# A change to a kernel

A Trainium2 kernel in raw Bass. Each change is traced through the code before it is run; then its result is given, and at the end why.

## The inputs

From the reference program:

~~~python
D_MODEL = 1024
BATCH = 1
SEQ = 512
DEPTH = 1
HEAD_DIM = 64
N_META = 16
BLOCK_Q = 128
PAD = BLOCK_Q - N_META
SEG_BLOCKS = 8
SUB = 64
RWKV_HEADS = 6
SB_HEADS = 5
FOX_HEADS = 5
RWKV_W = RWKV_HEADS * HEAD_DIM
SB_W = SB_HEADS * HEAD_DIM
FOX_W = FOX_HEADS * HEAD_DIM
DECAY_RANK = 64
ICLR_RANK = 64
N_BRANCH = 3
SHIFT_W = 3 * RWKV_W + DECAY_RANK + ICLR_RANK
REST_W = 3 * SB_W + 3 * FOX_W + FOX_HEADS + N_BRANCH * D_MODEL
D_IN = SHIFT_W + REST_W
N_GROUPS = 4
EXPERTS_PER_GROUP = 4
N_EXPERTS = N_GROUPS * EXPERTS_PER_GROUP
TOP_K = 2
D_EXPERT = 256
NORM_EPS = 1e-6
RWKV_LN_EPS = 64e-5
NEG_INF = -1e30
kernel_name = "hybrid_rwkv7_stickbreak_fox_hiermoe"
~~~

The reference program's inputs, by name, type and shape:

~~~text
x: float32 [1, 512, 1024]
meta_tokens: float32 [16, 1024]
norm1_g: float32 [1, 1024]
w_in: float32 [1, 1024, 6277]
rwkv_mu: float32 [1, 1280]
rwkv_w_up: float32 [1, 64, 384]
rwkv_w0: float32 [1, 384]
rwkv_a_up: float32 [1, 64, 384]
rwkv_a0: float32 [1, 384]
rwkv_k_k: float32 [1, 6, 64]
rwkv_k_a: float32 [1, 6, 64]
rwkv_r_k: float32 [1, 6, 64]
rwkv_ln_g: float32 [1, 384]
rwkv_ln_b: float32 [1, 384]
fox_f_b: float32 [1, 5]
fox_q_g: float32 [1, 64]
fox_k_g: float32 [1, 64]
w_p_rwkv: float32 [1, 384, 1024]
w_p_sb: float32 [1, 320, 1024]
w_p_fox: float32 [1, 320, 1024]
w_out: float32 [1, 1024, 1024]
norm2_g: float32 [1, 1024]
moe_wg: float32 [1, 1024, 4]
moe_bg: float32 [1, 4]
moe_we: float32 [1, 1024, 16]
moe_be: float32 [1, 16]
moe_w_gate: float32 [1, 16, 1024, 256]
moe_w_up: float32 [1, 16, 1024, 256]
moe_w_down: float32 [1, 16, 256, 1024]
~~~

## The kernel

This version passes the check below. Parts that the changes do not touch are left out, as marked.

~~~python
from contextlib import ExitStack
import concourse.bass as bass
from concourse import mybir
F32 = mybir.dt.float32
U32 = mybir.dt.uint32
I32 = mybir.dt.int32
ALU = mybir.AluOpType
ACT = mybir.ActivationFunctionType
AX = mybir.AxisListType.X
P = 128
D = 1024
DC = D // P
META = 16
SEQ = 512
L = META + SEQ
HALF = L // 2
NT = SEQ // P
HD = 64
RH, SH, FH = 6, 5, 5
RW, SW, FW = RH * HD, SH * HD, FH * HD
RC = RW // P
SHIFT_W = 3 * RW + 2 * HD
SC = SHIFT_W // P
# ... lines 24 to 35 left out
CH = 64
# ... lines 37 to 44 left out
LN_EPS = 64e-5
DECAY = 0.6065306597126334
NEG = -1e30
EARLY_GATES = 5
# ... lines 49 to 69 left out
    for e, last in LOADS:
# ... lines 71 to 74 left out
PLAN = weight_slots()
SLOT_OF = {e: s for e, s, _ in PLAN}
# ... lines 77 to 92 stand in the diff
                 wp_r, wp_s, wp_f, w_out, g2, wg, bg, we, be, m_gate, m_up, m_down, out):
    n2_dram = nc.dram_tensor("n2_rows", [SEQ, D], F32, kind="Internal").ap()
    f_dram = nc.dram_tensor("forget_rows", [FH, L], F32, kind="Internal").ap()
    with ExitStack() as ctx:
        def sb(name, shape, dt=F32):
            return ctx.enter_context(nc.sbuf_tensor(name, shape, dt))
        sems = {}
        def sem(name):
            if name not in sems:
                sems[name] = ctx.enter_context(nc.semaphore(name))
            return sems[name]
        ctx.enter_context(nc.allow_non_contiguous_dma("small parameter vectors"))
        ps = ctx.enter_context(nc.psum_tensor("ps", [P, 8, 512], F32))
        psf = ps[:].rearrange("p b n -> p (b n)")
        ident = sb("ident", [P, P])
# ... lines 108 to 116 stand in the diff
        lev_st = sb("lev_st", [P, 6, CH], U32)
        reset = sb("reset", [P, L])
# ... lines 119 to 134 left out
        stat = sb("stat", [P, 16])
        f_min = sb("f_min", [P, 4])
        f_sum = sb("f_sum", [P, 4])
        f_inv = sb("f_inv", [P, 2])
        h = sb("h", [P, NT, D])
        yT_all = sb("yT_all", [P, 9, SEQ])
        yT = [yT_all[:, 3 * i:3 * i + 3, :] for i in range(3)]
# ... lines 142 to 144 left out
        def carve(shape, dt=F32, start=None):
            if start is not None:
                at[0] = start
            n = 1
            for s in shape:
                n *= s
            v = arena[:, at[0]:at[0] + n]
            at[0] += n
            assert at[0] <= ARENA, at[0]
            if len(shape) == 2:
                v = v.rearrange("p (a b) -> p a b", a=shape[0])
            if len(shape) == 3:
                v = v.rearrange("p (a b c) -> p a b c", a=shape[0], b=shape[1])
            return v
        U = carve([SC, L + 1])
        QK = carve([10, L])
        QKV_flat = arena[:, SC * (L + 1):]
        V = carve([5, 2 * SW])
        flog = carve([5, FH])
        nT = carve([DC, L])
        base = at[0]
        At = carve([RC, L], start=base)
        Rt, Bt, Kt = carve([RC, L]), carve([RC, L]), carve([RC, L])
# ... lines 168 to 192 left out
        norm_rs = [tmp_shift[:, 1, :], arena[:, ta_at + DC * RING_W:ta_at + DC * RING_W + L]]
        assert DC * RING_W + L <= 2 * RC * L
# ... lines 195 to 213 stand in the diff
        gates_hi = carve([3 * DC - GATES_H - GATES_LO, SEQ])
        gates_lo = carve([GATES_LO, SEQ], start=0)
# ... lines 216 to 279 left out
        for i, (_, cols) in enumerate(pieces):
# ... lines 281 to 308 left out
        out_bank = lambda t, k: (2 if t == 0 else 4) + k
        def qchunk(kind, i, part):
# ... lines 311 to 320 stand in the diff
            def done(ins, s=chain):
                count[s] = count.get(s, 0) + 1
                ins.then_inc(sem(s), 1)
                eng.wait_ge(sem(s), count[s])
            return done
        @block.sync
        def _(sp):
# ... lines 328 to 338 left out
            par = sem("params_in")
            for dst, src in ((muc, mu.rearrange("(c p) -> p c", p=P)),
# ... lines 341 to 345 left out
                sp.dma_start(dst, src).then_inc(par, 16)
            for i in range(1, RING):
                load_piece(i)
            par = sem("g1_in")
            sp.wait_ge(par, 16)
            swapped = lambda z, i: z.rearrange("(c h p) -> h p c", h=2, p=HD)[1 - i]
            for dst, src in ((lgc[0:64], swapped(ln_g, 0)), (lgc[64:128], swapped(ln_g, 1)), (lbc[0:64], swapped(ln_b, 0)), (lbc[64:128], swapped(ln_b, 1)),
# ... lines 353 to 360 left out
                sp.dma_start(dst, src).then_inc(par, 16)
# ... lines 362 to 378 left out
            sp.wait_ge(sem("fill_psum"), 1 + last_group(N_SHIFT + 2))
            for n in range(EARLY_GATES):
# ... lines 381 to 387 stand in the diff
            for dc in range(DC):
                if dc == 1:
# ... lines 390 to 394 left out
                for i in range(2):
                    sp.dma_start(wpr[dc % 2][64 * i:64 * i + 64, 0:3, :], wp_r[:, cs].rearrange("(c h p) n -> h p c n", h=2, p=HD)[1 - i]).then_inc(s, 16)
                for b, w in ((1, wp_s), (2, wp_f)):
                    sp.dma_start(wpr[dc % 2][:, 3 * b:3 * b + 2, :], w[0:256, cs].rearrange("(c p) n -> p c n", p=P)).then_inc(s, 16)
                    lo = 64 * (b - 1)
                    sp.dma_start(wpr[dc % 2][lo:lo + 64, 3 * b + 2, :], w[256:320, cs]).then_inc(s, 16)
                if dc == 4:
                    sp.wait_ge(sem("proj_used"), GATES_H)
                    for t in range(NT):
# ... lines 404 to 411 stand in the diff
                sp.dma_start(w1[s][:, 0, :, :], m_gate[e, :, :].rearrange("(p c) n -> p c n", c=DC)).then_inc(sem(f"moe_w{s}"), 16)
                sp.dma_start(w1[s][:, 1, :, :], m_up[e, :, :].rearrange("(p c) n -> p c n", c=DC)).then_inc(sem(f"moe_w{s}"), 16)
            def expert_out(i):
                e, s, _ = PLAN[i]
# ... lines 416 to 464 left out
        def _(pool):
            done = follow(pool, "pool_chain")
            g = nc.gpsimd
            def masked(ap, fill_in, op, pattern, base_, mult, fill=0.0):
                done(g.memset(ap, fill_in))
                done(g.affine_select(out=ap, in_=ap, pattern=pattern, compare_op=op, fill=fill, base=base_,
                                     channel_multiplier=mult))
            done(g.memset(ident[:], 1.0))
# ... lines 473 to 487 stand in the diff
            done(g.memset(reset[:, 0:1], 0.0))
            done(g.memset(reset[:, META:L:CH], 0.0), "consts_ready")
# ... lines 490 to 505 left out
            done(g.iota(iota_f[:], [[1, P]], base=0, channel_multiplier=0, allow_small_or_imprecise_dtypes=True))
            done(g.iota(iota_row[:], [[1, NE]], base=0, channel_multiplier=0, allow_small_or_imprecise_dtypes=True))
# ... lines 508 to 519 stand in the diff
                q = slice(0, P) if m < 4 else slice(64, P)
                z = QK[q, 4 + m, :]
# ... lines 522 to 528 left out
            pool.wait_ge(sem("fcum_ready"), 1)
            g.dma_start(f_dram[:, :], fcum[0:FH, :]).then_inc(sem("f_rows"), 16)
            pool.wait_ge(sem("f_rows"), 16)
# ... lines 532 to 550 stand in the diff
            def sums_in(src, ids, s):
                g.indirect_dma_start(out=so_far[:, s, :], out_offset=None, in_=src[:, :],
                                     in_offset=bass.IndirectOffsetOnAxis(ap=ids, axis=0)).then_inc(sem(f"sum_in{s}"), 16)
            def final_rows(col, s):
                g.indirect_dma_start(out=out[:, :], out_offset=bass.IndirectOffsetOnAxis(ap=dest[:, col:col + 1], axis=0),
                                     in_=yo[s], in_offset=None, bounds_check=SEQ - 1, oob_is_err=False).then_inc(sem(f"y_out{s}"), 16)
            def rows_back(col, s):
                g.indirect_dma_start(out=out[:, :], out_offset=bass.IndirectOffsetOnAxis(ap=dest[:, col:col + 1], axis=0),
                                     in_=yo[s], in_offset=None, bounds_check=SEQ - 1, oob_is_err=False, compute_op=ALU.add).then_inc(sem(f"y_out{s}"), 16)
# ... lines 560 to 603 left out
        def _(act):
# ... lines 605 to 634 left out
            def group_out():
                f = out_n[0]
                out_n[0] += 1
                _, kind, j, i = groups[f]
# ... lines 639 to 670 left out
            for n, j in enumerate(chunk_at):
# ... lines 672 to 687 left out
                if n == 7:
                    act.wait_ge(sem("cum_ready"), RC)
# ... lines 690 to 753 left out
            for c in range(RC):
                act.wait_ge(sem("var_ready"), c + 1)
# ... lines 756 to 758 left out
            done(a.activation(fl[:, 0:20], fl[:, 0:20], ACT.Exp, scale=-1.0))
            done(a.activation(fl[0:16, 20:25], fl[0:16, 20:25], ACT.Exp, scale=-1.0))
# ... lines 761 to 805 stand in the diff
                done(a.activation(gate(n), gate(n), ACT.Sigmoid), "gate_ready")
            done(a.activation(stat[:, 8:9], stat[:, 0:1], ACT.Copy), "act_phase")
# ... lines 808 to 831 left out
            def hidden_T(t, s, slot_free):
# ... lines 833 to 835 left out
                a.activation(hT[:, s, :, :].rearrange("p c n -> p (c n)"), ps[:, 3, 0:2 * P], ACT.Copy).then_inc(sem("hT_ready"), 1)
# ... lines 837 to 841 left out
            def y_low(t, s, col, stores):
# ... lines 843 to 845 left out
                a.activation(yo[s][:, 0:512], ps[:, 4, :], ACT.Copy, scale=coef[:, col:col + 1]).then_inc(sem("y_low"), 1)
# ... lines 847 to 862 left out
        def _(dve):
            v = nc.vector
            done = follow(dve, "dve_chain")
            ts, tt, stt = v.tensor_scalar, v.tensor_tensor, v.scalar_tensor_tensor
# ... lines 867 to 893 left out
            r_, k_, v_ = U[:, 0:3, 1:], U[:, 3:6, 1:], U[:, 6:9, 1:]
# ... lines 895 to 906 left out
                done(v.tensor_tensor_scan(tc_[:, c, :], reset[:], ta[:, c, :], 0.0, ALU.mult, ALU.add), "cum_ready")
# ... lines 908 to 915 left out
            dve.wait_ge(sem("consts_ready"), 1)
# ... lines 917 to 950 left out
            def gate_logits(n):
                dve.wait_ge(sem("gate_psum"), n + 1)
                done(v.tensor_copy(gate(n), ps[:, gate_bank(n), :]), "gate_out")
            dve.wait_ge(sem("g1_in"), PARAMS_B)
            done(tt(rw[:], rw[:], g2c.rearrange("p (c a) -> p c a", a=1).broadcast_to([P, DC, NG + NE]), ALU.mult))
            dve.wait_ge(sem("consts_ready"), 2)
# ... lines 957 to 1010 left out
            done(tt(flog[0:16, 4, :], flog[0:16, 4, :], fb[0:16, :], ALU.add), "f_pre")
            dve.wait_ge(sem("act_phase"), 2)
# ... lines 1013 to 1025 stand in the diff
                    done(tt(y_, y_, var, ALU.mult))
                    done(ts(y_, y_, lgc[:, c - 1:c], lbc[:, c - 1:c], ALU.mult, ALU.add))
                    done(tt(y_, y_, tc_[:, c - 1, META:], ALU.add))
                    if c < RC:
# ... lines 1030 to 1118 stand in the diff
                    dve.wait_ge(sem("gate_ready"), n + 1)
                    dve.wait_ge(sem("proj_psum"), n + 1)
# ... lines 1121 to 1125 left out
            def residual(t, k):
# ... lines 1127 to 1129 left out
                cols = slice(512 * k, 512 * k + 512)
# ... lines 1131 to 1217 left out
            def y_final(t, s, ss, col):
                for k, landed_, s_ in ((0, "down_low", "y_low"), (1, "down_psum", "y_high")):
                    dve.wait_ge(sem(landed_), t + 1)
                    cols = slice(512 * k, 512 * k + 512)
# ... lines 1222 to 1288 left out
        def _(pe):
            mm = nc.tensor.matmul
            tr = nc.tensor.transpose
# ... lines 1292 to 1351 left out
            for i in range(N_SHIFT):
                if i >= 1:
                    pe.wait_ge(slot_sem(i), landed[i])
                for j in range(2):
# ... lines 1356 to 1361 left out
                    if n == 5:
                        pe.wait_ge(sem("consts_ready"), 1)
# ... lines 1364 to 1368 left out
            def qkv_products():
                for f, (i, kind, j, k) in enumerate(groups):
# ... lines 1371 to 1377 left out
                    for c in range(DC):
                        if kind == "tail":
                            k0, r = KT[k]
# ... lines 1381 to 1386 left out
                        else:
                            nw = pieces[i][1][0][1]
                            k0, r = KT[k]
# ... lines 1390 to 1397 left out
            def gate_products():
                for n in range(3 * DC):
                    pe.wait_ge(sem(f"tile_in{n % 4}"), 16 * (n // 4 + 2))
                    if n >= 2:
                        pe.wait_ge(sem("gate_out"), n - 1)
# ... lines 1403 to 1408 left out
            def fill(count):
                for _ in range(count):
                    next(gate_steps, None)
# ... lines 1412 to 1416 left out
            pe.wait_ge(sem("act_phase"), 1)
            pe.wait_ge(sem("dve_phase"), 1)
            pe.wait_ge(sem("head_out"), 2 * RC)
            pe.wait_ge(sem("fill_out"), 2)
            pe.wait_ge(sem("consts_ready"), 2)
            quads = [slice(0, 64), slice(64, 128)]
            half = lambda q, n=CH: slice(CH * q, CH * q + n)
            def meta_units(bank, w, lhs, rhs, m, k=CH, start=True, stop=True):
                for p in range(RC):
                    for q in range(2):
                        ins = mm(ps[half(q, m), bank, p * w:(p + 1) * w], lhs(half(q, k), p), rhs(half(q, k), p), start=start, stop=stop, skip_group_check=not (start and stop))
                return ins
            mfill = dict(META_FILL)
            mrow = lambda z, n: (lambda q, p: z[q, p, 0:n])
            mid = lambda q, p: ident2[q, :]
# ... lines 1432 to 1438 stand in the diff
            msq = lambda z: mrow(z, META)
            for lv in range(1, 4):
# ... lines 1441 to 1444 left out
                meta_units(4, META, msq(mNT), msq(mT), META, META).then_inc(sem("H_psum"), 1)
# ... lines 1446 to 1449 left out
                meta_units(0, META, msq(mH), msq(mTT), META, META).then_inc(sem("G_psum"), 1)
# ... lines 1451 to 1453 left out
            meta_units(5, CH, msq(mTT), mrow(mAKV, CH), META, META).then_inc(sem("w2_psum"), 1)
# ... lines 1455 to 1472 left out
            idq = lambda r, c: ident2[r, :]
# ... lines 1474 to 1480 left out
            for p in range(RC):
                cm = lambda z: (lambda r, c: z[r, p, META + c * CH:META + (c + 1) * CH])
                um = lambda z: (lambda r, c: z[r, c, :])
                vsrc = lambda r, c: U[r, 6 + p, 1 + META + c * CH:1 + META + (c + 1) * CH]
# ... lines 1485 to 1488 left out
                side_by_side((7, cm(At), cm(Bt), 0, 0), (0, cm(Bt), cm(At), 0, 1)).then_inc(sem("n_psum"), 1)
                if p >= 1:
                    pe.wait_ge(sem("affine_ready"), 3 * p)
# ... lines 1492 to 1498 stand in the diff
                    pe.wait_ge(sem("T_ready"), 4 + 6 * p + lv)
                    side_by_side((5, um(NTm), um(Tm), 0, 1), (7, *extra[lv - 1], 0, 0)).then_inc(sem("H_psum"), 1)
# ... lines 1501 to 1517 left out
                side_by_side((5, um(TTm), um(AtT), 1, 0), (7, cm(Bt), idq, 0, 0)).then_inc(sem("w1_psum"), 1)
# ... lines 1519 to 1533 left out
            for c in range(NCH):
                for p in range(RC):
# ... lines 1536 to 1542 left out
                    for q in range(2):
                        ins = mm(ps[half(1 - q), 5 + p, c * CH:(c + 1) * CH], state[half(q), :], body(Rt, p)[half(q), c, :], start=True, stop=True)
# ... lines 1545 to 1621 stand in the diff
                        pe.wait_ge(sem("tail_scores"), gi + 1)
                    ins = mm(psf[:, o + k0:o + k1], QK[q64, cq, qs], QK[q64, ck, k0:k1], start=True, stop=True)
# ... lines 1624 to 1652 stand in the diff
            for dc in range(DC):
                pe.wait_ge(sem(f"late{dc % 2}"), LATE_IN + 16 * 6 * (dc // 2 + 1))
                bank = lambda b: (0, 1, 2, 3, 4, 5)[(n + b) % 6]
                for b in range(3):
# ... lines 1657 to 1663 stand in the diff
                        ins.then_inc(sem("proj_psum"), 1)
                for k in range(2):
                    for b in (1, 2):
                        rs = slice(64 * (b - 1), 64 * b)
                        cols = slice(256 * k, 256 * k + 256)
# ... lines 1669 to 1837 left out
~~~

## The check

Each version is built for the chip and then run in the instruction-level simulator with its race detector on. The run must end, and the outputs must be finite and agree with the reference within bounds. A version can fail by a data race, a semaphore race, a deadlock, NaN or inf, wrong values, a read of memory that it has not written, or a refusal by the build. The simulator fills memory that was never written with NaN and refuses most reads of bytes that still belong to an earlier tile.

## Change 1, to the kernel above

~~~diff
--- before.py
+++ after.py
@@ -77,16 +77,15 @@
 TURN_OF = {e: 1 + sum(z == s for _, z, _ in PLAN[:i]) for i, (e, s, _) in enumerate(PLAN)}
 SLOT0_LOADS = sum(s == 0 for _, s, _ in PLAN)
 KT = [(128 * i, min(128, L - 128 * i)) for i in range(5)]
-SB_GROUPS = [(0, 1), (2, 3), (4,)]
-SB_N = [min(SEQ, L - k0) for k0, _ in KT]
-SB_COL = (0, 0, 0, SB_N[2], SB_N[2] + SB_N[3])
-SB_W = (SB_N[0], SB_N[1], SB_N[2] + SB_N[3] + SB_N[4])
-SB_FILL = ((12, 6, 6, 8), (12, 6, 6, 8), (6, 3, 3, 4))
-FOX_GROUPS = [(0, 1), (2, 3), (4,)]
+SB, FOX = "sb", "fox"
+GROUPS = [((SB, 0), (SB, 1)), ((SB, 2), (SB, 3)), ((SB, 4), (FOX, 4)), ((FOX, 0), (FOX, 1)), ((FOX, 2), (FOX, 3))]
+SB_UNITS, FOX_FIRST = 3 * NT, 2 * NT
 FOX_N = [META + P * (i + 1) for i in range(NT)]
 FOX_AT = [sum(FOX_N[:i]) for i in range(NT + 1)]
-FOX_FILL = ((2, 3, 2), (2, 3, 2), (1, 2, 1))
-FOX_UNITS = [(g, i) for g in range(len(FOX_GROUPS)) for i in range(NT)]
+UNIT_FILL = ((2, 3, 1), (2, 4, 2), (3, 4, 2), (2, 4, 1))
+UNITS = [(g, i) for g in range(len(GROUPS)) for i in range(NT)]
+NU = len(UNITS)
+heads_of = lambda u, kind: [(j, hh) for j, (k_, hh) in enumerate(GROUPS[UNITS[u][0]]) if k_ == kind]
 GATES_H = 8
 GATES_LO = 10
 def hybrid_layer(nc, x, meta, g1, w_in, mu, w_up, w0, a_up, a0, k_k, k_a, r_k, ln_g, ln_b, f_b, q_g, k_g,
@@ -108,9 +107,8 @@
         ones = sb("ones", [P, P])
         head_ones = sb("head_ones", [P, P])
         tri_lt = sb("tri_lt", [P, P])
-        tri_sb = sb("tri_sb", [P, P])
-        neg_ones = sb("neg_ones", [P, P])
         ident2 = sb("ident2", [P, CH])
+        centre2 = sb("centre2", [P, CH])
         strict_st = sb("strict_st", [P, CH])
         incl_st = sb("incl_st", [P, CH])
         lev_ts = sb("lev_ts", [P, 6, CH], U32)
@@ -195,19 +193,9 @@
         mask_tmp = yT[0][:, 0, 0:6 * CH].rearrange("p (a b) -> p a b", a=6)
         fbias = carve([FH, FOX_AT[NT]], start=base)
         fcum = carve([L])
-        s_a = carve([2, 2 * SEQ])
-        carve([64])
-        key_tile = carve([4 * sum(SB_W)])
-        starts = [2 * sum(SB_W[:b]) for b in range(4)]
-        s_b = [key_tile[:, starts[b]:starts[b + 1]].rearrange("p (j n) -> p j n", j=2) for b in range(3)]
-        s_c = [key_tile[:, starts[3] + starts[b]:starts[3] + starts[b + 1]].rearrange("p (j n) -> p j n", j=2) for b in range(3)]
-        of_tile = lambda z, i: z[min(i, 2)][0:KT[i][1], :, SB_COL[i]:SB_COL[i] + SB_N[i]]
-        p_f = key_tile[:, 0:4 * L].rearrange("p (a j n) -> p a j n", a=2, j=2)
-        pT = key_tile[:, 4 * L:4 * L + 4 * 5 * P].rearrange("p (a j k n) -> p a j k n", a=2, j=2, k=5)
-        assert 4 * L + 4 * 5 * P <= 4 * sum(SB_W)
-        later_flat = yT[2].rearrange("p a n -> p (a n)")
-        later_0 = later_flat[:, 0:2 * SB_N[1]].rearrange("p (j n) -> p j n", j=2)
-        later_1 = later_flat[:, 2 * SB_N[1]:2 * SB_N[1] + 2 * SB_N[2]].rearrange("p (j n) -> p j n", j=2)
+        s_e = carve([2, 2 * L]).rearrange("p a (j n) -> p a j n", j=2)
+        p_f = carve([2, 2 * L]).rearrange("p a (j n) -> p a j n", j=2)
+        pT = carve([4, 5 * P]).rearrange("p (a j) (k n) -> p a j k n", a=2, k=5)
         gate_w = carve([4, DC, P])
         early_w = yT_all[:, 3:9, :].rearrange("p a n -> p (a n)").rearrange("p (s c n) -> p s c n", s=EARLY_SLOTS, c=DC)
         weights_of_gate = lambda n: early_w[:, n % EARLY_SLOTS, :, :] if n < EARLY_GATES else gate_w[:, (n + 1) % 4, :, :]
@@ -311,10 +299,13 @@
             if i < 4:
                 return {"sb": 0, "fox": 4}[kind] + 2 * part + i // 2, 64 * (i % 2)
             return 8 + part, {"sb": 0, "fox": 64}[kind]
-        def sticks(b, nh):
-            return ps[:, 2 * b:2 * b + nh, 0:SB_W[b]]
-        def stick(i, j):
-            return ps[0:KT[i][1], 2 * min(i, 2) + j, SB_COL[i]:SB_COL[i] + SB_N[i]]
+        def scores_of(u, j0, nh):
+            n = FOX_N[UNITS[u][1]]
+            stride = 512 if n <= 512 else n
+            o = 1536 * (u % 2) + stride * j0
+            return psf[:, o:o + nh * stride].rearrange("p (j n) -> p j n", j=nh)[:, :, 0:n]
+        def weights_of(u, j0, nh):
+            return p_f[:, u % 2, j0:j0 + nh, 0:FOX_N[UNITS[u][1]]]
         block = ctx.enter_context(nc.Block())
         def follow(eng, chain):
             count = {}
@@ -381,7 +372,7 @@
                 gate_weights(n)
             sp.wait_ge(sem("dve_phase"), 2)
             sp.wait_ge(sem("act_phase"), 2)
-            sp.wait_ge(sem("ln_psum"), 2 * RC)
+            sp.wait_ge(sem("ln_psum"), RC)
             for n in range(EARLY_GATES, 3 * DC):
                 gate_weights(n)
             sp.wait_ge(sem("dve_phase"), 3)
@@ -404,8 +395,8 @@
                         sp.dma_start(h[:, t, :], x[t * P:(t + 1) * P, :]).then_inc(sem(f"tile_in{t}"), 16)
                 if dc == 1:
                     sp.wait_ge(sem("dve_phase"), 4)
-                    sp.wait_ge(sem("act_phase"), 4)
-                    sp.wait_ge(sem("of_psum"), len(FOX_UNITS))
+                    sp.wait_ge(sem("act_phase"), 3)
+                    sp.wait_ge(sem("of_psum"), NU)
                     sp.dma_start(wout[:], w_out.rearrange("(c p) n -> p c n", p=P)).then_inc(sem("wout_in"), 16)
             def expert_in(i):
                 e, s, _ = PLAN[i]
@@ -473,15 +464,14 @@
             done(g.affine_select(out=ident[:], in_=ident[:], pattern=[[1, P]], compare_op=ALU.is_equal, fill=0.0, base=0,
                                  channel_multiplier=-1), "ident_ready")
             done(g.memset(ones[:], 1.0))
-            done(g.memset(neg_ones[:], -1.0))
             masked(tri_lt[:], 1.0, ALU.is_gt, [[1, P]], 0, -1)
-            masked(tri_sb[:], -1.0, ALU.is_ge, [[-1, P]], 0, 1)
             done(g.memset(head_ones[:], 0.0))
             for i in range(2):
                 done(g.memset(head_ones[64 * i:64 * i + 64, 64 * i:64 * i + 64], 1.0))
             for i in range(2):
                 q = slice(64 * i, 64 * i + 64)
                 masked(ident2[q, :], 1.0, ALU.is_equal, [[1, CH]], 0, -1)
+                done(g.tensor_scalar(centre2[q, :], ident2[q, :], 1.0 / HD, None, ALU.subtract))
                 masked(strict_st[q, :], 1.0, ALU.is_gt, [[1, CH]], 0, -1)
                 masked(incl_st[q, :], 1.0, ALU.is_ge, [[1, CH]], 0, -1)
             done(g.memset(reset[:], 1.0))
@@ -508,12 +498,10 @@
             done(g.iota(fall_row[:], [[-1, NE]], base=NE, channel_multiplier=0, allow_small_or_imprecise_dtypes=True))
             done(g.iota(dump_id[:], [[0, 1]], base=SEQ + 1, channel_multiplier=1, allow_small_or_imprecise_dtypes=True))
             done(g.iota(choice_id[:], [[SEQ, 2], [P, NT]], base=1, channel_multiplier=1, allow_small_or_imprecise_dtypes=True), "consts_ready")
-            def before_query(i, nh):
-                r = KT[i][1]
-                q0 = META if i == 0 else 0
-                a = of_tile(s_c, i)[:, 0:nh, 0:r - q0]
-                g.affine_select(out=a, in_=a, pattern=[[0, nh], [1, r - q0]], compare_op=ALU.is_gt, fill=0.0, base=q0,
-                                channel_multiplier=-1).then_inc(sem("A_ready"), 1)
+            pool.wait_ge(sem("cum_ready"), RC)
+            done(g.memset(reset[:], 1.0))
+            done(g.affine_select(out=reset[:, L - P - META:L], in_=reset[:, L - P - META:L], pattern=[[-1, P + META]], compare_op=ALU.is_gt, fill=0.0,
+                                 base=META - 1, channel_multiplier=1), "consts_ready")
             pool.wait_ge(sem("rs_ready"), RC + 1)
             done(g.tensor_tensor(qg8, qg8, kgc, ALU.mult))
             for m in range(6):
@@ -532,19 +520,20 @@
             for i in range(NT):
                 src = f_dram[:, 0:FOX_N[i]].rearrange("(a h) n -> a h n", a=1).broadcast_to([P, FH, FOX_N[i]])
                 g.dma_start(fbias[:, :, FOX_AT[i]:FOX_AT[i + 1]], src).then_inc(sem("f_rows"), 16)
-            pool.wait_ge(sem("f_rows"), 16 * (NT + 1))
-            for i in range(NT):
+            def causal_bias(i):
                 d = fbias[:, :, FOX_AT[i + 1] - P:FOX_AT[i + 1]]
                 g.affine_select(out=d, in_=d, pattern=[[0, FH], [-1, P]], compare_op=ALU.is_ge, fill=NEG, base=0,
                                 channel_multiplier=1).then_inc(sem("consts_ready"), 1)
-            for gi, grp in enumerate(SB_GROUPS):
-                pool.wait_ge(sem("A_exp"), 3 * gi + 1)
-                for i in (2, 3, 4):
-                    before_query(i, len(grp))
-                pool.wait_ge(sem("A_exp"), 3 * gi + 2)
-                before_query(1, len(grp))
-                pool.wait_ge(sem("A_exp"), 3 * gi + 3)
-                before_query(0, len(grp))
+            for u in range(SB_UNITS):
+                pool.wait_ge(sem("A_exp"), u + 1)
+                nh = len(heads_of(u, SB))
+                a = p_f[:, u % 2, 0:nh, FOX_N[UNITS[u][1]] - P - META:FOX_N[UNITS[u][1]]]
+                g.affine_select(out=a, in_=a, pattern=[[0, nh], [-1, P + META]], compare_op=ALU.is_gt, fill=0.0, base=META,
+                                channel_multiplier=1).then_inc(sem("A_ready"), 1)
+                if u == NT - 1:
+                    pool.wait_ge(sem("f_rows"), 16 * (NT + 1))
+                if u >= NT - 1 and u < 2 * NT - 1:
+                    causal_bias(u - NT + 1)
             def rows_in(col, s):
                 g.indirect_dma_start(out=xg[s], out_offset=None, in_=n2_dram[:, :],
                                      in_offset=bass.IndirectOffsetOnAxis(ap=idx[:, col:col + 1], axis=0)).then_inc(sem(f"xg_in{s}"), 16)
@@ -761,45 +750,51 @@
             done(a.activation(fl[:, 0:20], fl[:, 0:20], ACT.Ln, bias=1.0))
             done(a.activation(fl[0:16, 20:25], fl[0:16, 20:25], ACT.Ln, bias=1.0), "f_ready")
             act.wait_ge(sem("dve_phase"), 2)
-            act.wait_ge(sem("ln_psum"), 2 * RC)
+            act.wait_ge(sem("ln_psum"), RC)
             act.wait_ge(sem("fnorm_done"), 6)
-            u = 0
-            for gi, grp in enumerate(SB_GROUPS):
-                nh = len(grp)
-                for b in (2, 1, 0):
-                    act.wait_ge(sem("z_psum"), u + 2 if gi >= 1 and b == 2 else u + 1)
-                    if u >= 2:
-                        act.wait_ge(sem("sp_ready"), u - 1)
-                    e = s_a[:, u % 2, 0:nh * SB_W[b]].rearrange("p (j n) -> p j n", j=nh)
-                    done(a.activation(e, sticks(b, nh), ACT.Abs))
-                    done(a.activation(e, e, ACT.Exp, scale=-1.0))
-                    done(a.activation(e, e, ACT.Ln, bias=1.0), "l_ready")
-                    u += 1
-                if gi >= 1:
-                    act.wait_ge(sem("o_psum"), gi)
-                for k, b in enumerate((2, 1, 0)):
-                    act.wait_ge(sem("w_psum"), 3 * gi + k + 1)
-                    done(a.activation(s_c[b][:, 0:nh, :], sticks(b, nh), ACT.Exp), "A_exp")
-            done(a.activation(stat[:, 8:9], stat[:, 0:1], ACT.Copy), "act_phase")
-            act.wait_ge(sem("dve_phase"), 3)
-            def probabilities(u):
-                gi, i = FOX_UNITS[u]
-                act.wait_ge(sem("m_ready"), u + 1)
-                for j in range(len(FOX_GROUPS[gi])):
+            def softplus_part(u):
+                hs = heads_of(u, SB)
+                if not hs:
+                    return
+                act.wait_ge(sem("s_ready"), u + 1)
+                if u >= 2:
+                    act.wait_ge(sem("sp_ready"), u - 1)
+                e = s_e[:, u % 2, 0:len(hs), 0:FOX_N[UNITS[u][1]]]
+                done(a.activation(e, scores_of(u, 0, len(hs)), ACT.Abs))
+                done(a.activation(e, e, ACT.Exp, scale=-1.0))
+                done(a.activation(e, e, ACT.Ln, bias=1.0), "l_ready")
+            def weights(u):
+                fx = heads_of(u, FOX)
+                if u < SB_UNITS:
+                    act.wait_ge(sem("r_ready"), u + 1)
+                    z = weights_of(u, 0, len(heads_of(u, SB)))
+                    done(a.activation(z, z, ACT.Exp), "A_exp")
+                if fx:
+                    act.wait_ge(sem("m_ready"), u - FOX_FIRST + 1)
+                for j, _ in fx:
                     c = 2 * (u % 2) + j
-                    z = p_f[:, u % 2, j, 0:FOX_N[i]]
+                    z = p_f[:, u % 2, j, 0:FOX_N[UNITS[u][1]]]
                     ins = a.activation(z, z, ACT.Exp, scale=-1.0, bias=f_min[:, c:c + 1], accum_out=f_sum[:, c:c + 1])
-                    done(ins, "p_ready" if j == len(FOX_GROUPS[gi]) - 1 else "act_chain")
-            probabilities(0)
-            for u, (gi, i) in enumerate(FOX_UNITS):
-                if len(FOX_GROUPS[gi]) == 2:
-                    act.wait_ge(sem("pT_psum"), u + 1)
-                    if u >= 2:
-                        act.wait_ge(sem("of_psum"), u - 1)
-                    a.activation(pT[:, u % 2, 1, 0:i + 1, :], ps[:, 3 * (u % 2) + 1, 0:(i + 1) * P].rearrange("p (k n) -> p k n", n=P), ACT.Copy).then_inc(sem("pTs_ready"), 1)
-                if u + 1 < len(FOX_UNITS):
-                    probabilities(u + 1)
-            act.wait_ge(sem("pT_psum"), len(FOX_UNITS))
+                    done(ins, "p_ready" if j == fx[-1][0] else "act_chain")
+            softplus_part(0)
+            weights(0)
+            softplus_part(1)
+            for u, (gi, i) in enumerate(UNITS):
+                b0, cols = 3 * (u % 2), slice(i * P, (i + 1) * P)
+                act.wait_ge(sem("pT_psum"), u + 1)
+                if u >= 2:
+                    act.wait_ge(sem("of_psum"), u - 1)
+                a.activation(pT[:, u % 2, 1, 0:i + 1, :], ps[:, b0 + 1, 0:(i + 1) * P].rearrange("p (k n) -> p k n", n=P), ACT.Copy).then_inc(sem("pTs_ready"), 1)
+                act.wait_ge(sem("of_psum"), u + 1)
+                if gi == 2:
+                    done(a.activation(yT[1][0:64, 2, cols], ps[0:64, b0 + 2, 256:256 + P], ACT.Copy))
+                    done(a.activation(yT[2][64:128, 2, cols], ps[64:128, b0 + 2, 256:256 + P], ACT.Copy), "of_used")
+                else:
+                    done(a.activation(yT[1][:, gi, cols] if gi < 2 else yT[2][:, gi - 3, cols], ps[:, b0 + 2, 256:256 + P], ACT.Copy), "of_used")
+                if u + 1 < NU:
+                    weights(u + 1)
+                if u + 2 < NU:
+                    softplus_part(u + 2)
             done(a.activation(stat[:, 8:9], stat[:, 0:1], ACT.Copy), "act_phase")
             for n in range(3 * DC):
                 act.wait_ge(sem("gate_out"), n + 1)
@@ -1013,13 +1008,8 @@
             gate_logits(1)
             for c in range(RC + 1):
                 if c < RC:
-                    dve.wait_ge(sem("ln_psum"), 2 * c + 2)
-                    mean, var, sq, y_ = (z[:, c, 0:SEQ] for z in (Bt, Kt, At, yT[0]))
-                    done(ts(mean, ps[:, 0, :], 1.0 / HD, None, ALU.mult))
-                    done(tt(sq, mean, mean, ALU.mult))
-                    done(stt(var, ps[:, 1, :], 1.0 / HD, sq, ALU.mult, ALU.subtract), "ln_used")
-                    done(ts(var, var, 0.0, LN_EPS, ALU.max, ALU.add), "var_ready")
-                    done(tt(y_, y_, mean, ALU.subtract))
+                    dve.wait_ge(sem("ln_psum"), c + 1)
+                    done(ts(Kt[:, c, 0:SEQ], ps[:, 6 + c % 2, :], 1.0 / HD, LN_EPS, ALU.mult, ALU.add), "var_ready")
                 if c >= 1:
                     var, y_ = Kt[:, c - 1, 0:SEQ], yT[0][:, c - 1, :]
                     dve.wait_ge(sem("rs_ready"), RC + 6 + c)
@@ -1030,89 +1020,73 @@
                         gate_logits(c + 1)
             done(v.memset(stat[:, 13:14], 0.0), "dve_phase")
             dve.wait_ge(sem("fcum_psum"), 1)
-            done(v.tensor_tensor_scan(fcum[0:FH, :], ones[0:FH, 0:1].broadcast_to([FH, L]), psf[0:FH, 0:L], 0.0, ALU.mult, ALU.add), "fcum_ready")
+            done(v.tensor_tensor_scan(fcum[0:FH, :], ones[0:FH, 0:1].broadcast_to([FH, L]), psf[0:FH, 2048:2048 + L], 0.0, ALU.mult, ALU.add), "fcum_ready")
             for n in range(RC + 1, EARLY_GATES):
                 gate_logits(n)
-            dve.wait_ge(sem("ln_psum"), 2 * RC)
+            dve.wait_ge(sem("ln_psum"), RC)
             dve.wait_ge(sem("fnorm_done"), 6)
-            u = 0
             gates_out, steps = EARLY_GATES, 0
-            for gi, grp in enumerate(SB_GROUPS):
-                nh = len(grp)
-                if gi >= 1:
-                    dve.wait_ge(sem("w_psum"), 3 * gi)
-                for b in (2, 1, 0):
-                    dve.wait_ge(sem("l_ready"), u + 1)
-                    done(stt(s_b[b][:, 0:nh, :], sticks(b, nh), 0.0, s_a[:, u % 2, 0:nh * SB_W[b]].rearrange("p (j n) -> p j n", j=nh), ALU.max, ALU.add))
-                    for i in ((2, 3, 4) if b == 2 else (b,)):
-                        r = KT[i][1]
-                        q0 = META if i == 0 else 0
-                        z = of_tile(s_b, i)[:, 0:nh, 0:r - q0]
-                        done(tt(z, z, tri_lt[0:r, q0:r].rearrange("p (a n) -> p a n", a=1).broadcast_to([r, nh, r - q0]), ALU.mult),
-                             *(["sp_ready"] if i in (0, 1, 4) else []))
-                    if b == 2:
-                        s2_, s3_, s4_ = (of_tile(s_b, i)[:, 0:nh, :] for i in (2, 3, 4))
-                        d = SB_N[2] - SB_N[3]
-                        done(v.tensor_copy(later_1[:, 0:nh, 0:d], s2_[:, :, 0:d]))
-                        done(tt(later_1[:, 0:nh, d:], s2_[:, :, d:], s3_, ALU.add))
-                        z = later_1[0:KT[4][1], 0:nh, SB_N[2] - SB_N[4]:]
-                        done(tt(z, z, s4_, ALU.add))
-                    if b == 1:
-                        s1_ = of_tile(s_b, 1)[:, 0:nh, :]
-                        d = SB_N[1] - SB_N[2]
-                        done(v.tensor_copy(later_0[:, 0:nh, 0:d], s1_[:, :, 0:d]))
-                        done(tt(later_0[:, 0:nh, d:], s1_[:, :, d:], later_1[:, 0:nh, :], ALU.add))
-                    u += 1
-                steps += sum(SB_FILL[gi])
-                while gates_out < EARLY_GATES + steps // DC:
+            def gates_until(steps):
+                nonlocal gates_out
+                while gates_out < min(3 * DC, EARLY_GATES + steps // DC):
                     gate_logits(gates_out)
                     gates_out += 1
-                dve.wait_ge(sem("o_psum"), gi + 1)
-                rows = 64 * nh
-                done(v.tensor_copy(yT[1][0:rows, gi, :], ps[0:rows, 4, :]), "sb_used")
-            done(v.memset(stat[:, 13:14], 0.0), "dve_phase")
-            dve.wait_ge(sem("act_phase"), 3)
-            steps = DC * (gates_out - EARLY_GATES)
-            dve.wait_ge(sem("consts_ready"), NT + 2)
-            def biased(u):
-                gi, i = FOX_UNITS[u]
-                nh, n = len(FOX_GROUPS[gi]), FOX_N[i]
-                stride = 512 if n <= 512 else n
-                dve.wait_ge(sem("s_ready"), u + 1)
+            def later_keys(u):
+                hs, n = heads_of(u, SB), FOX_N[UNITS[u][1]]
+                dve.wait_ge(sem("l_ready"), u + 1)
                 if u >= 2:
                     dve.wait_ge(sem("pT_psum"), u - 1)
-                for j, hh in enumerate(FOX_GROUPS[gi]):
+                z, w = scores_of(u, 0, len(hs)), weights_of(u, 0, len(hs))
+                done(stt(w, z, 0.0, s_e[:, u % 2, 0:len(hs), 0:n], ALU.max, ALU.add), "sp_ready")
+                for j, _ in hs:
+                    back = p_f[:, u % 2, j, 0:n][:, ::-1]
+                    done(v.tensor_tensor_scan(back, reset[:, L - n:L][:, ::-1], back, 0.0, ALU.mult, ALU.add))
+                done(tt(w, z, w, ALU.subtract), "r_ready")
+            def biased(u):
+                fx, i = heads_of(u, FOX), UNITS[u][1]
+                n = FOX_N[i]
+                dve.wait_ge(sem("s_ready"), u + 1)
+                dve.wait_ge(sem("pT_psum"), u - 1)
+                for j, hh in fx:
                     c = 2 * (u % 2) + j
-                    o = 1536 * (u % 2) + stride * j
-                    ins = v.tensor_tensor_reduce(p_f[:, u % 2, j, 0:n], psf[:, o:o + n], fbias[:, hh, FOX_AT[i]:FOX_AT[i + 1]], -1.0, -NEG, ALU.add, ALU.min,
+                    ins = v.tensor_tensor_reduce(p_f[:, u % 2, j, 0:n], scores_of(u, j, 1)[:, 0, :], fbias[:, hh, FOX_AT[i]:FOX_AT[i + 1]], -1.0, -NEG, ALU.add, ALU.min,
                                                  f_min[:, c:c + 1])
-                    done(ins, "m_ready" if j == nh - 1 else "dve_chain")
-            biased(0)
-            for u, (gi, i) in enumerate(FOX_UNITS):
-                nh, n, nk, par = len(FOX_GROUPS[gi]), FOX_N[i], i + 1, u % 2
-                dve.wait_ge(sem("p_ready"), u + 1)
-                done(v.reciprocal(f_inv[:, 0:nh], f_sum[:, 2 * par:2 * par + nh]))
-                z = p_f[:, par, 0:nh, 0:n]
+                    done(ins, "m_ready" if j == fx[-1][0] else "dve_chain")
+            def normalised(u):
+                fx = heads_of(u, FOX)
+                j0, nh, n = fx[0][0], len(fx), FOX_N[UNITS[u][1]]
+                dve.wait_ge(sem("p_ready"), u - FOX_FIRST + 1)
+                c = 2 * (u % 2) + j0
+                done(v.reciprocal(f_inv[:, 0:nh], f_sum[:, c:c + nh]))
+                z = weights_of(u, j0, nh)
                 done(tt(z, z, f_inv[:, 0:nh].rearrange("p (j a) -> p j a", a=1).broadcast_to([P, nh, n]), ALU.mult), "pn_ready")
-                if u + 1 < len(FOX_UNITS):
-                    biased(u + 1)
+            dve.wait_ge(sem("consts_ready"), 3)
+            later_keys(0)
+            for u, (gi, i) in enumerate(UNITS):
+                par, b0, nk, fill_ = u % 2, 3 * (u % 2), i + 1, UNIT_FILL[i]
                 dve.wait_ge(sem("pT_psum"), u + 1)
                 if u >= 2:
                     dve.wait_ge(sem("of_psum"), u - 1)
-                done(v.tensor_copy(pT[:, par, 0, 0:nk, :], ps[:, 3 * par, 0:nk * P].rearrange("p (k n) -> p k n", n=P)))
-                v.tensor_copy(pT[0:16, par, 0:nh, nk, :], ps[0:16, 3 * par + 2, 0:nh * P].rearrange("p (j n) -> p j n", n=P)).then_inc(sem("pTs_ready"), 1)
-                steps += sum(FOX_FILL[gi][0:2])
-                while gates_out < min(3 * DC, EARLY_GATES + steps // DC):
-                    gate_logits(gates_out)
-                    gates_out += 1
-                steps += FOX_FILL[gi][2]
-                dve.wait_ge(sem("of_psum"), u + 1)
-                lo = 64 if nh == 1 else 0
-                done(v.tensor_copy(yT[2][lo:P, gi, i * P:(i + 1) * P], ps[lo:P, 3 * par + 2, 256:256 + P]), "of_used")
+                done(v.tensor_copy(pT[:, par, 0, 0:nk, :], ps[:, b0, 0:nk * P].rearrange("p (k n) -> p k n", n=P)))
+                v.tensor_copy(pT[0:META, par, :, nk, 0:META], ps[0:META, b0 + 2, 0:2 * META].rearrange("p (j n) -> p j n", j=2)).then_inc(sem("pTs_ready"), 1)
+                gates_until(steps + fill_[0] + fill_[1])
+                steps += sum(fill_)
+                if u + 1 == FOX_FIRST:
+                    dve.wait_ge(sem("consts_ready"), NT + 3)
+                if u + 1 < NU:
+                    if u + 1 < SB_UNITS:
+                        later_keys(u + 1)
+                    if u + 1 >= FOX_FIRST:
+                        biased(u + 1)
+                    if u + 2 == SB_UNITS:
+                        done(v.memset(stat[:, 13:14], 0.0), "dve_phase")
+                    gates_until(steps + UNIT_FILL[UNITS[u + 1][1]][0])
+                    if u + 1 >= FOX_FIRST:
+                        normalised(u + 1)
             done(v.memset(stat[:, 13:14], 0.0), "dve_phase")
             for n in range(gates_out, 3 * DC):
                 gate_logits(n)
-            dve.wait_ge(sem("of_psum"), len(FOX_UNITS))
+            dve.wait_ge(sem("of_psum"), NU)
             n = 0
             for dc in range(DC):
                 for b in range(3):
@@ -1432,7 +1406,7 @@
             meta_units(4, META, mrow(At, CH), mrow(Bt, META), CH)
             meta_units(6, META, mrow(Bt, CH), mrow(At, META), CH)
             meta_units(0, META, mrow(Kt, CH), mrow(At, META), CH)
-            meta_units(7, CH, lambda q, p: U[q, 6 + p, 1:1 + CH], mid, CH)
+            meta_units(7, CH, lambda q, p: U[q, 6 + p, 1:1 + CH], lambda q, p: centre2[q, :], CH)
             meta_units(5, CH, mrow(Kt, CH), mid, CH)
             meta_units(1, CH, mrow(Bt, CH), mid, CH).then_inc(sem("n_psum"), 1)
             fill_qkv(mfill["gram"])
@@ -1492,7 +1466,7 @@
                     pe.wait_ge(sem("y0_ready"), p)
                 side_by_side((4, cm(Bt), cm(At), 0, 0), (6, cm(At), idq, 0, 1)).then_inc(sem("nt_psum"), 1)
                 fill_qkv(TURN_FILL)
-                extra = ((cm(Kt), cm(At)), (vsrc, idq), (cm(Kt), cm(Rt)), (cm(Kt), idq), (cm(Bt), cm(Rt)))
+                extra = ((cm(Kt), cm(At)), (vsrc, lambda r, c: centre2[r, :]), (cm(Kt), cm(Rt)), (cm(Kt), idq), (cm(Bt), cm(Rt)))
                 for lv in range(1, 6):
                     if lv >= 2:
                         pe.wait_ge(sem("x_out"), 3 + 6 * p + lv - 1)
@@ -1545,77 +1519,20 @@
                     if c == NCH - 1:
                         ins.then_inc(sem("y_psum"), 1)
                 fill(1)
-            fill(4)
-            pe.wait_ge(sem("act_phase"), 2)
-            for c in range(RC):
-                if c >= 1:
-                    pe.wait_ge(sem("ln_used"), c)
-                for q, z in enumerate((yT[0], Rt)):
-                    mm(ps[:, q, :], head_ones[:], z[:, c, 0:SEQ], start=True, stop=True).then_inc(sem("ln_psum"), 1)
-                fill((3, DC - 1)[c] if c < 2 else 0)
-            fill(DC)
-            pe.wait_ge(sem("ln_used"), RC)
-            pe.wait_ge(sem("f_ready"), 1)
-            for i, (k0, r) in enumerate(KT):
-                ins = tr(psf[0:FH, k0:k0 + r], flog[0:r, i, :], ident[0:r, 0:r])
-            ins.then_inc(sem("fcum_psum"), 1)
-            for gi, grp in enumerate(SB_GROUPS):
-                nh, room = len(grp), SB_FILL[gi]
-                for i in (2, 3, 4, 1, 0) if gi == 0 else (1, 2, 3, 4, 0):
-                    k0, n = KT[i][0], SB_N[i]
-                    if gi >= 1 and i == 2:
-                        pe.wait_ge(sem("sb_used"), gi)
-                    if (gi, i) == (0, 0):
-                        pe.wait_ge(sem("fcum_ready"), 1)
-                    if (gi, i) == (0, 1):
-                        pe.wait_ge(sem("gate_out"), EARLY_GATES)
-                    for j, hh in enumerate(grp):
-                        cq, bq = qchunk("sb", hh, 0)
-                        ck, _ = qchunk("sb", hh, 1)
-                        q64 = slice(bq, bq + 64)
-                        keys = QKV_flat[q64, ck * L + k0:ck * L + k0 + P]
-                        o = ps[:, 2 * min(i, 2) + j, SB_COL[i]:SB_COL[i] + n]
-                        ins = mm(o, keys, QK[q64, cq, L - n:L], start=(i <= 2), stop=False, skip_group_check=True)
-                    if i in (0, 1, 4):
-                        ins.then_inc(sem("z_psum"), 1)
-                fill(room[0])
-                def minus_later(i):
-                    r, n = KT[i][1], SB_N[i]
-                    for j in range(nh):
-                        ins = mm(stick(i, j), tri_sb[0:r, 0:r], of_tile(s_b, i)[:, j, :], start=False, stop=(i == 4), skip_group_check=True)
-                        if i < 2:
-                            ins = mm(stick(i, j)[:, n - SB_N[i + 1]:n], neg_ones[:, 0:r], (later_0, later_1)[i][:, j, :], start=False, stop=True, skip_group_check=True)
-                        for i2 in range(i + 1, 5) if i >= 2 else ():
-                            r2, n2_ = KT[i2][1], SB_N[i2]
-                            ins = mm(stick(i, j)[:, n - n2_:n], neg_ones[0:r2, 0:r], of_tile(s_b, i2)[:, j, :], start=False, stop=(i2 == 4), skip_group_check=True)
-                    return ins
-                for k, tiles in enumerate(((2, 3, 4), (1,), (0,))):
-                    pe.wait_ge(sem("sp_ready"), 3 * gi + k + 1)
-                    for i in tiles:
-                        ins = minus_later(i)
-                    ins.then_inc(sem("w_psum"), 1)
-                    fill(room[k + 1])
-                for k, tiles in enumerate(((2, 3, 4), (1,), (0,))):
-                    pe.wait_ge(sem("A_ready"), 5 * gi + 3 + k)
-                    for i in tiles:
-                        r, n = KT[i][1], SB_N[i]
-                        for j, hh in enumerate(grp):
-                            ins = mm(ps[64 * j:64 * j + 64, 4, SEQ - n:], V[0:r, i, hh * HD:(hh + 1) * HD], of_tile(s_c, i)[:, j, :], start=(i == 2), stop=(i == 0), skip_group_check=True)
-                ins.then_inc(sem("o_psum"), 1)
             def scores(u):
-                gi, i = FOX_UNITS[u]
-                grp, n = FOX_GROUPS[gi], FOX_N[i]
+                gi, i = UNITS[u]
+                grp, n = GROUPS[gi], FOX_N[i]
                 stride = 512 if n <= 512 else n
                 qs = slice(META + i * P, META + (i + 1) * P)
                 if u == 1:
-                    pe.wait_ge(sem("dve_phase"), 3)
+                    pe.wait_ge(sem("gate_out"), EARLY_GATES)
+                    pe.wait_ge(sem("fcum_ready"), 1)
                 if u >= 2:
                     pe.wait_ge(sem("of_used"), u - 1)
-                parts = [(0, 512, n), (0, 0, 512), (1, n - 32, n), (1, 0, n - 32)] if n > 512 else [(0, 0, n), (1, 0, n)]
-                for j, k0, k1 in parts[0:len(parts) if len(grp) == 2 else len(parts) // 2]:
-                    hh = grp[j]
-                    cq, bq = qchunk("fox", hh, 0)
-                    ck, _ = qchunk("fox", hh, 1)
+                for j, k0, k1 in [(0, 512, n), (0, 0, 512), (1, n - 32, n), (1, 0, n - 32)] if n > 512 else [(0, 0, n), (1, 0, n)]:
+                    kind, hh = grp[j]
+                    cq, bq = qchunk(kind, hh, 0)
+                    ck, _ = qchunk(kind, hh, 1)
                     q64 = slice(bq, bq + 64)
                     o = 1536 * (u % 2) + stride * j
                     if n > 512 and (j, k0) == (1, 0):
@@ -1624,29 +1541,47 @@
                     if k0 == 512:
                         ins.then_inc(sem("tail_scores"), 1)
                 ins.then_inc(sem("s_ready"), 1)
-            NU = len(FOX_UNITS)
             scores(0)
-            for u, (gi, i) in enumerate(FOX_UNITS):
-                grp, room, b0 = FOX_GROUPS[gi], FOX_FILL[gi], 3 * (u % 2)
+            fill(4)
+            pe.wait_ge(sem("act_phase"), 2)
+            for c in range(RC):
+                if c >= 1:
+                    pe.wait_ge(sem("var_ready"), c)
+                mm(ps[:, 6 + c % 2, :], head_ones[:], Rt[:, c, 0:SEQ], start=True, stop=True).then_inc(sem("ln_psum"), 1)
+                fill((3, DC - 1)[c] if c < 2 else 0)
+            fill(DC)
+            pe.wait_ge(sem("var_ready"), RC)
+            pe.wait_ge(sem("f_ready"), 1)
+            for i, (k0, r) in enumerate(KT):
+                ins = tr(psf[0:FH, 2048 + k0:2048 + k0 + r], flog[0:r, i, :], ident[0:r, 0:r])
+            ins.then_inc(sem("fcum_psum"), 1)
+            for u, (gi, i) in enumerate(UNITS):
+                grp, room, b0 = GROUPS[gi], UNIT_FILL[i], 3 * (u % 2)
                 fill(room[0])
                 if u + 1 < NU:
                     scores(u + 1)
                 fill(room[1])
-                pe.wait_ge(sem("pn_ready"), u + 1)
-                for j in range(len(grp)):
+                if u < SB_UNITS:
+                    pe.wait_ge(sem("A_ready"), u + 1)
+                if u >= FOX_FIRST:
+                    pe.wait_ge(sem("pn_ready"), u - FOX_FIRST + 1)
+                for j in range(2):
                     for k in range(i + 1):
                         tr(ps[:, b0 + j, k * P:(k + 1) * P], p_f[:, u % 2, j, k * P:(k + 1) * P], ident[:])
-                for j in range(len(grp)):
-                    ins = tr(ps[0:16, b0 + 2, j * P:(j + 1) * P], p_f[:, u % 2, j, (i + 1) * P:(i + 1) * P + 16], ident[:])
+                for j in range(2):
+                    ins = mm(ps[0:META, b0 + 2, j * META:(j + 1) * META], p_f[:, u % 2, j, (i + 1) * P:(i + 1) * P + META], ident[:, P - META:P], start=True, stop=True)
                 ins.then_inc(sem("pT_psum"), 1)
                 fill(room[2])
-                pe.wait_ge(sem("pTs_ready"), sum(len(FOX_GROUPS[g_]) for g_, _ in FOX_UNITS[:u + 1]))
+                pe.wait_ge(sem("pTs_ready"), 2 * (u + 1))
                 for k in range(i + 2):
-                    r = P if k <= i else 16
-                    for j, hh in enumerate(grp):
-                        row = 64 * j if len(grp) == 2 else 64
-                        vs = slice(SW + hh * HD, SW + (hh + 1) * HD)
-                        ins = mm(ps[row:row + 64, b0 + 2, 256:256 + P], V[0:r, k, vs], pT[0:r, u % 2, j, k, :], start=(k == 0), stop=(k == i + 1), skip_group_check=True)
+                    last = k == i + 1
+                    for j, (kind, hh) in enumerate(grp):
+                        o = ps[64 * j:64 * j + 64, b0 + 2, 256:256 + P]
+                        v0 = (0 if kind == SB else SW) + hh * HD
+                        if last:
+                            ins = mm(o[:, P - META:P], V[0:META, k, v0:v0 + HD], pT[0:META, u % 2, j, k, 0:META], start=False, stop=True, skip_group_check=True)
+                        else:
+                            ins = mm(o, V[:, k, v0:v0 + HD], pT[:, u % 2, j, k, :], start=(k == 0), stop=False, skip_group_check=True)
                 ins.then_inc(sem("of_psum"), 1)
             fill(8 * 3 * DC)
             n = 0
@@ -1657,7 +1592,7 @@
                     if n + b >= 6:
                         pe.wait_ge(sem("proj_used"), n + b - 5)
                     if (dc, b) == (0, 2):
-                        pe.wait_ge(sem("dve_phase"), 4)
+                        pe.wait_ge(sem("of_used"), NU)
                     for c in range(3 if b == 0 else 2):
                         ins = mm(ps[:, bank(b), :], wpr[dc % 2][:, 3 * b + c, :], yT[b][:, c, :], start=(c == 0), stop=(b == 0 and c == 2), skip_group_check=(b > 0))
                     if b == 0:
~~~

### Trace

1. Hunks in order.
   - Constants: `GROUPS` has five head pairs; `UNITS` is 5×4 = 20, `SB_UNITS` = 12, `FOX_FIRST` = 8.
   - SBUF: `tri_sb` and `neg_ones` go; `centre2` comes.
   - Arena: `s_e`, `p_f`, `pT` replace `s_a` and `key_tile`.
   - Helpers: `scores_of` and `weights_of` come.
   - sync: `ln_psum` is awaited at RC, `act_phase` at 3, `of_psum` at NU.
   - pool: `reset` is rebuilt; causal biases interleave with the `A_ready` masks.
   - ACT: one unit loop, which also evacuates outputs (`of_used`).
   - DVE: no mean; suffix sums by reversed scan.
   - PE: `centre2` in both transposes of v; `scores(0)` is early; ln uses banks 6/7; fcum uses bank 4 onward; tails are matmuls.

2. Space. FOX_N = 144, 272, 400, 528. Old region: 2048 + 64 + 4·1344 = 7488 floats. New: 2112 + 2112 + 2560 = 6784. The arena shrinks, so its assert is safe. `gate_w` moves 704 floats lower. Its first load waits for `dve_phase` 2, `act_phase` 2 and `ln_psum` RC, but not for `fnorm_done`. Could it touch pool's norm rows? The offset of `ta_at` is left out, so this stays open.

3. Is centring v the same as subtracting the mean? `centre2` is ident2 − 1/64, and each transpose yields v[c'] − mean(v). Outputs and state are linear in v along the value axis, so y has zero mean and `ps/HD + LN_EPS` is the variance plus epsilon. The bonus in `tc_` is added after normalisation, as before. `centre2` is written before the pool's first `consts_ready`, which PE awaits.

4. ln banks. c = 0, 1, 2 use banks 6, 7, 6. The y products used 5 to 7, and PE waits `act_phase` 2 first; their evacuation lines are left out. c = 2 overwrites bank 6 after `var_ready` 2, and DVE's read of c = 0 is covered by `var_ready` 1. Late gates might use banks 6/7 too: the old kernel needed `gate_out` 5 before `(0, 1)`, so 40 gate steps were issued by the last `fill(DC)`, and those fills are unchanged. Gate 5 therefore starts only after `var_ready` RC.

5. `scores(0)` writes banks 0 and 1, columns 0:144, before the `act_phase` 2 wait. Do earlier readers remain? The recurrence's bank lines are left out, so no printed line shows a conflict. It reads SB rows 0:64 and 64:128 of chunks 0 and 2 (or their key part); pool's norm writes chunks 4 to 7, and rows 64:128 of 8 and 9. No overlap.

6. `scores(1)` writes banks 3 and 4. It waits `gate_out` 5 and `fcum_ready` 1; the scan of psf 2048:2576 is finished. The bank 2 tail of unit 0 follows the same waits.

7. Stick mask. Query is 16 + 128i + p, and key in the last 144 columns is 128i + y. Valid means y ≤ p + 15. `reset` keeps 1 for y < p + 15, so the reversed scan meets 0 at y = p + 15 and restarts with that key's softplus. Going down it accumulates inclusively, and z minus that sum is the log weight. Pool's select keeps 16 + p − y > 0, the same set. Values outside are finite: z − softplus(z) ≤ 0. The rewrite of `reset` waits `cum_ready` RC, its last printed scan; DVE waits `consts_ready` 3. The scan runs in place, each element read at its own position before its write.

8. Is the 16-column tail enough? Tail key 128 + m needs p ≥ 113 + m (stick) or p ≥ 112 + m (fox), so only queries 112 to 127 matter. `ident[:, P - META:P]` selects them and the product adds into `o[:, P - META:P]`. The tail's `start=True` clears bits in bank b0+2, quadrant 0; the Trainium skill's PSUM page says such a clear leaves data alone. Output at 256:384 starts afterwards with k = 0 in each half, and no clear follows before its last add.

9. i = 3: n = 528, stride 528. Head 1's last part is 1024:1056, in bank b0+2; the others stay inside banks. `tail_scores` reaches gi + 1, one per group. Unit 11 mixes kinds: ACT reads 0:528 and DVE reads 528:1056, sharing bank b0+1. DVE's `biased(11)` follows `later_keys(11)`, which waited `l_ready` 12, after ACT's read.

10. Slot reuse. `scores(2)` waits `of_used` 1; `scores(19)` waits 18. `s_e` for u = 2 waits `sp_ready` 1. `p_f` for u = 2 waits `pT_psum` 1. `pT` for u = 2 waits `of_psum` 1 on both writers. `pTs_ready` gets one increment from each of ACT and DVE per unit, and neither can give the next unit's before PE passes 2(u+1). Transposes over scores wait `A_ready` below u = 12 and, from u = 8, `pn_ready`; together they follow every score read.

11. Waits around unit u. ACT gives `of_used` u+1, then `weights(u+1)` waits `r_ready` u+2. DVE gets there because `softplus_part(u+1)` ran one trip earlier. `softplus_part(u+2)` needs `scores(u+2)`, which PE issues in unit u+1 after `of_used` u+1. No circle. First trip: `weights(0)` needs `scores(0)` and `consts_ready` 3. Pool's `f_rows` wait at u = 3 needs `fcum_ready`, given before DVE's loop; four biases bring `consts_ready` to 7 = NT + 3, awaited at u = 7 after pool's u = 6.

12. Gates. Fills per group total 6+8+9+7 = 30, five groups 150 of 152; the rest go in `fill(8 * 3 * DC)`. Gate n needs gate n−2 out, eight steps back. Across room 1 the lag could reach nine, but DVE's second `gates_until` adds room 0 before `normalised`, needing nothing PE has not issued. No deadlock.

13. Phases. `dve_phase` is 2 after ln, 3 after `later_keys(11)`, 4 at the end; `act_phase` is 3 after the unit loop, matching the new sync wait. What the `dve_phase` 3 loads overwrite is left out. It follows the last read of `s_e`. Projection b = 1 reads `yT[1]`, last written at unit 11, covered by `of_used` 18. `yT[2]` and bank 2 wait `of_used` NU.

14. Early gate weights lie in `yT[1]` and `yT[2]`. ACT first writes there after `of_psum` 1, later in PE's order than every early gate matmul; TensorE matmuls complete in program order. Group 2 puts stick rows in 0:64 of `yT[1]` and fox rows in 64:128 of `yT[2]`, the slices `rs` reads.

15. Weighing. No printed line yields a fault. The riskiest new access is the reuse of PSUM banks by `scores(u + 1)`, closed by `pe.wait_ge(sem("of_used"), u - 1)`. What remains is the early `scores(0)`, the shifted `gate_w`, and the loads behind `dve_phase` 3, whose overlaps are not printed; a fault there would be a data race. The forecast is that the version passes.

Verdict before the run: it passes the check (chance of passing: 77 in 100).

### Result

The version passed the check. It also gave the right result on a Trainium2 chip.

## Why change 1 passed

A near version failed with a data race:

~~~text
PsumBankConflict: PSUM bank conflict (core 0): DVE READ(ps) and the earlier Activation READ(ps) both use PSUM bank 4, partitions 0-31, and nothing orders them: the earlier instruction is Activation instruction #235 and engine DVE is only synchronized with Activation instructions through #234.
Prior Instruction I-1575 : ACT Activation wait:S[sp_ready]>=10 out=[dt.float32@arena_set+26323:[[41100, 128], [1, 528]]] in=[dt.float32@ps_set+1536:[[4096, 128], [1, 528]], 0, 1, 0] func=ActivationFunctionType.Abs  update:S[act_chain]++1
[cut]
~~~

From that version to this one:

~~~diff
--- before.py
+++ after.py
@@ -766,4 +766,8 @@
             def weights(u):
                 fx = heads_of(u, FOX)
+                if u < SB_UNITS:
+                    act.wait_ge(sem("r_ready"), u + 1)
+                    z = weights_of(u, 0, len(heads_of(u, SB)))
+                    done(a.activation(z, z, ACT.Exp), "A_exp")
                 if fx:
                     act.wait_ge(sem("m_ready"), u - FOX_FIRST + 1)
@@ -773,8 +777,4 @@
                     ins = a.activation(z, z, ACT.Exp, scale=-1.0, bias=f_min[:, c:c + 1], accum_out=f_sum[:, c:c + 1])
                     done(ins, "p_ready" if j == fx[-1][0] else "act_chain")
-                if u < SB_UNITS:
-                    act.wait_ge(sem("r_ready"), u + 1)
-                    z = weights_of(u, 0, len(heads_of(u, SB)))
-                    done(a.activation(z, z, ACT.Exp), "A_exp")
             softplus_part(0)
             weights(0)
@@ -1075,8 +1075,8 @@
                     dve.wait_ge(sem("consts_ready"), NT + 3)
                 if u + 1 < NU:
+                    if u + 1 < SB_UNITS:
+                        later_keys(u + 1)
                     if u + 1 >= FOX_FIRST:
                         biased(u + 1)
-                    if u + 1 < SB_UNITS:
-                        later_keys(u + 1)
                     if u + 2 == SB_UNITS:
                         done(v.memset(stat[:, 13:14], 0.0), "dve_phase")
~~~

The tightest place is unit 11, the only unit with n = 528 that mixes kinds. `scores_of` gives base 1536 and stride 528. ACT's `Abs` reads columns 1536:2064, banks 3 and 4; DVE's `biased(11)` reads 2064:2592, banks 4 and 5. The columns are disjoint, the bank is shared. `biased` itself waits only for `s_ready` 12 and `pT_psum` 10, two PE increments that say nothing about ACT's `Abs` of unit 11.

In the passing version `later_keys(u + 1)` stands before `biased(u + 1)`. Its `dve.wait_ge(sem("l_ready"), u + 1)` waits for 12, given by the `Ln` that follows the `Abs` in ACT's chain, so DVE enters bank 4 after ACT's read has ended.

The near version ran `biased` first. The message names that `Abs`: `sp_ready` >= 10 is u = 11, its input is 528 wide at `ps_set+1536`, and DVE was synchronized only through the instruction before it. Units 8 to 10 have n of at most 400 and stride 512, so their heads use separate banks.

The deciding rule is per bank and quadrant, reads against reads included. The message applies it, and the Trainium skill's PSUM page reports `PSUM_COLLISION` for a ScalarE read with a VectorE read even at disjoint columns. The accompanying move inside `weights` does not supply this order.

The trace in hindsight. The forecast was right. Step 9 decided it: it found both heads of unit 11 in bank b0+1 and closed the conflict with `l_ready` 12. Step 15 ranked the reuse behind `of_used` as riskiest, while the near version broke at the bank share of step 9. Steps 2, 5 and 13 left doubts on unprinted lines: the shifted `gate_w`, the early `scores(0)` and the loads after `dve_phase` 3. The pass settles these for the simulator; the separate chip run gave the right result. Step 4's count of 40 gate steps also rests on fills not all printed, inferred from the old wait for `gate_out` 5.

To carry over. When two heads are packed in PSUM at a stride that is not a whole bank and different engines read them, list the banks of each read for the widest unit and find the wait that orders the two engines. A wait on the matmul that wrote the scores does not order the two readers.
